# A change to a kernel

A Trainium2 kernel in Tile. Each change is traced through the code before it is run; then its result is given, and at the end why.

## The inputs

From the reference program:

~~~python
D_MODEL = 1024
BATCH = 1
SEQ = 1024
DEPTH = 1
EPS = 1e-6
D_FF = 2816
MLA_HEADS = 8
MLA_Q_RANK = 384
MLA_KV_RANK = 256
MLA_NOPE = 64
MLA_ROPE = 32
MLA_V = 64
MLA_THETA = 10000.0
MLA_WIDTH = MLA_HEADS * MLA_V
DIL_HEADS = 8
DIL_HEAD_DIM = 64
DIL_PATTERNS = ((128, 1), (512, 4), (2048, 16))
DIL_WIDTH = DIL_HEADS * DIL_HEAD_DIM
ROPE_THETA = 500000.0
ROPE_DIM = DIL_HEAD_DIM // 4
N_BRANCH = 2
Q_BLOCK = 128
NEG = -1e30
IN_SPLITS = (MLA_Q_RANK, MLA_KV_RANK, MLA_ROPE, DIL_WIDTH, DIL_WIDTH, DIL_WIDTH, N_BRANCH * D_MODEL)
IN_DIM = int(sum(IN_SPLITS))
kernel_name = 'hybrid_mla_dilated_macaron_block'
_drawn_inputs = setup_inputs
def setup_inputs(seed: int = 0) -> dict:
    key = jax.random.key(seed)
    ks = iter(jax.random.split(key, 32))
    def w(shape, fan_in):
        return jax.random.normal(next(ks), (DEPTH,) + shape, jnp.float32) * (fan_in ** -0.5)
    def gain(n):
        return 1.0 + 0.05 * jax.random.normal(next(ks), (DEPTH, n), jnp.float32)
    x = jax.random.normal(next(ks), (BATCH, SEQ, D_MODEL), jnp.float32)
    offset = jax.random.randint(next(ks), (BATCH, 1), 0, 4096, dtype=jnp.int32)
    positions = (offset + jnp.arange(SEQ, dtype=jnp.int32)[None, :]).astype(jnp.int32)
    return {
        'x': x,
        'positions': positions,
        'ffn1_pre_g': gain(D_MODEL),
        'ffn1_post_g': gain(D_MODEL),
        'ffn1_w_gate': w((D_MODEL, D_FF), D_MODEL),
        'ffn1_w_up': w((D_MODEL, D_FF), D_MODEL),
        'ffn1_w_down': w((D_FF, D_MODEL), D_FF),
        'mix_pre_g': gain(D_MODEL),
        'w_in': w((D_MODEL, IN_DIM), D_MODEL),
        'b_gate': 0.1 * jax.random.normal(next(ks), (DEPTH, N_BRANCH * D_MODEL), jnp.float32),
        'q_norm_g': gain(MLA_Q_RANK),
        'w_uq': w((MLA_Q_RANK, MLA_HEADS * (MLA_NOPE + MLA_ROPE)), MLA_Q_RANK),
        'kv_norm_g': gain(MLA_KV_RANK),
        'w_uk': w((MLA_KV_RANK, MLA_HEADS * MLA_NOPE), MLA_KV_RANK),
        'w_uv': w((MLA_KV_RANK, MLA_HEADS * MLA_V), MLA_KV_RANK),
        'w_branch_a': w((MLA_WIDTH, D_MODEL), MLA_WIDTH),
        'w_branch_b': w((DIL_WIDTH, D_MODEL), DIL_WIDTH),
        'w_out': w((D_MODEL, D_MODEL), D_MODEL),
        'mix_post_g': gain(D_MODEL),
        'ffn2_pre_g': gain(D_MODEL),
        'ffn2_post_g': gain(D_MODEL),
        'ffn2_w_gate': w((D_MODEL, D_FF), D_MODEL),
        'ffn2_w_up': w((D_MODEL, D_FF), D_MODEL),
        'ffn2_w_down': w((D_FF, D_MODEL), D_FF),
    }
def setup_inputs(seed=0):
    import zlib
    import numpy as np
    out = dict(_drawn_inputs(seed))
    spreads = {}
    factors = {'q_norm_g': 2.949, 'ffn2_post_g': 3.734}
    for name, (base, spread) in spreads.items():
        noise = np.random.default_rng([zlib.crc32(name.encode()), seed]).standard_normal(out[name].shape)
        drawn = base * np.exp(spread * noise) if base else spread * noise
        out[name] = __import__('jax').numpy.asarray(drawn.astype(out[name].dtype))
    for name, factor in factors.items():
        out[name] = (out[name] * factor).astype(out[name].dtype)
    return out
~~~

## The kernel

This version passes the check below. Parts that the changes do not touch are left out, as marked.

~~~python
import heapq
import math
import numpy as np
import concourse.bass as bass
import concourse.tile as tile
from concourse import mybir
F32 = mybir.dt.float32
F32R = mybir.dt.float32r
I32 = mybir.dt.int32
AF = mybir.ActivationFunctionType
ALU = mybir.AluOpType
AX = mybir.AxisListType
S = 1024
D = 1024
DFF = 2816
P = 128
NT = S // P
NK = D // P
EPS = 1e-6
NEG = -1e30
MAGIC = 12582912.0
C_ID = 0
C_B1 = C_ID + 128
C_B23 = C_B1 + 3 * 256
C_SEL = C_B23 + 2 * 256
C_SELT = C_SEL + 4 * 128
C_MJ = C_SELT + 4 * 128
C_INV = C_MJ + 4
C_END = C_INV + 24
def _parts(v, n, bits=12):
    r = []
    for _ in range(n - 1):
        e = math.floor(math.log2(abs(v))) - (bits - 1)
        q = math.trunc(v / 2.0**e) * 2.0**e
        r.append(q)
        v -= q
    r.append(v)
    return r
# ... lines 39 to 43 left out
    def cut(v, n):
        r = []
        for _ in range(n):
            f = float(v)
            if f == 0.0:
                r.append(0.0)
                continue
            e = math.floor(math.log2(abs(f))) - 11
            q = math.trunc(f / 2.0**e) * 2.0**e
            r.append(q)
            v -= decimal.Decimal(q)
        return r
    def residue(n):
        v = decimal.Decimal(n)
        return v - two_pi * (v / two_pi).to_integral_value()
# ... lines 59 to 84 left out
GATES_FROM = 5
class Event:
    def __init__(self, n=1):
        self.left, self.waiting = n, []
class Tokens:
    def __init__(self, n):
        self.free, self.waiting = n, []
class Plan:
    LAG = 0.2
    def __init__(self):
        self.now, self.seq = 0.0, 0
        self.heap, self.busy, self.queue = [], {}, {}
        self.alive = set()
    def _at(self, t, fn):
        self.seq += 1
        heapq.heappush(self.heap, (t, self.seq, fn))
    def spawn(self, gen, rank=5):
        self.alive.add(gen)
        self._at(self.now, lambda: self._step(gen, rank))
    def set(self, ev):
        ev.left -= 1
        if ev.left == 0:
            for fn in ev.waiting:
                self._at(self.now, fn)
            ev.waiting = []
    def release(self, tok, n=1):
        tok.free += n
        while tok.free > 0 and tok.waiting:
            tok.free -= 1
            self._at(self.now, heapq.heappop(tok.waiting)[2])
    def _step(self, gen, rank):
        while True:
            try:
                w = next(gen)
            except StopIteration:
                self.alive.discard(gen)
                return
            go = lambda: self._step(gen, rank)
            if isinstance(w, Event):
                if w.left <= 0:
                    continue
                w.waiting.append(go)
            elif isinstance(w, Tokens):
                if w.free > 0:
                    w.free -= 1
                    continue
                self.seq += 1
                heapq.heappush(w.waiting, (rank, self.seq, go))
            elif isinstance(w, tuple):
                self.seq += 1
                heapq.heappush(self.queue.setdefault(w[0], []), (rank, self.seq, w, go))
                self._serve(w[0])
            else:
                self._at(self.now + w, go)
            return
    def _serve(self, eng):
        q = self.queue.get(eng)
        if not q or self.busy.get(eng, 0.0) > self.now:
            return
        _, _, (_, dur, write), go = heapq.heappop(q)
        write()
        end = self.now + dur
        self.busy[eng] = end
        self._at(end, lambda: self._serve(eng))
        self._at(end + (2.0 if eng == "dma" else self.LAG), go)
    def run(self):
        while self.heap:
            self.now, _, fn = heapq.heappop(self.heap)
            fn()
        stuck = [(g.__name__, g.gi_frame.f_lineno) for g in self.alive]
        assert not stuck, f"processes wait for ever: {stuck}"
def build(tc, a, consts, out, dbg=None):
    from contextlib import ExitStack
    with ExitStack() as es:
        _build(tc, es, a, consts, out, dbg)
def _build(tc, es, a, consts, out, dbg):
    nc = tc.nc
    sb = es.enter_context(tc.tile_pool(name="sb", bufs=1))
    pp = es.enter_context(tc.tile_pool(name="pp", bufs=1, space=bass.MemoryType.PSUM))
    dr = es.enter_context(tc.tile_pool(name="dr", bufs=1, space=bass.MemoryType.DRAM))
    V, A, G, T = nc.vector, nc.scalar, nc.gpsimd, nc.tensor
# ... lines 166 to 168 left out
    NU = 30
    cnt = [0]
    def nm(s):
        cnt[0] += 1
        return f"{s}_{cnt[0]}"
    def slot(shape, dt=F32, name="u"):
        return sb.tile(shape, dt, tag="u", bufs=NU, name=nm(name))
    def half_slot(shape, dt=F32, name="t"):
        return sb.tile(shape, dt, tag="t", bufs=4, name=nm(name))
    def small(shape, dt=F32, name="m", bufs=4):
        return sb.tile(shape, dt, tag=f"m_{name}", bufs=bufs, name=nm(name))
    def two_banks():
        return pp.tile([P, 2, 512], F32, tag="s", bufs=2, name=nm("s"))
    def bank():
        return pp.tile([P, 512], F32, tag="b", bufs=4, name=nm("b"))
    def keep(shape, dt=F32, name="c"):
        return sb.tile(shape, dt, tag=name, name=name)
    S2 = Tokens(2)
    B1 = Tokens(4)
    def pe(cols, fn):
        return ("pe", cols / 2400.0, fn)
    def act(n, fn):
        return ("act", 0.1 + n * 0.00085, fn)
    def dve(n, fn):
        return ("dve", 0.07 + n * 0.00105, fn)
    def dve2(n, fn):
        return ("dve", 0.07 + n * 0.00058, fn)
    def pool(n, fn):
        return ("pool", 0.15 + n * 0.0021, fn)
    def dma(kb, fn):
        return ("dma", kb / 350.0, fn)
    def mm(o, terms):
        n = len(terms)
        for i, (l, r) in enumerate(terms):
            T.matmul(o, l, r, start=(i == 0), stop=(i == n - 1))
    def three(ah, al, bh, bl):
        return [(ah, bh), (ah, bl), (al, bh)]
# ... lines 206 to 209 left out
    V.memset(neg_half, -0.5)
    def rstd_steps(ssq, n, box):
        def write():
            v = small([P, 1], name="var")
            G.tensor_scalar(v, ssq, 1.0 / n, EPS, op0=ALU.mult, op1=ALU.add)
            r = small([P, 1], name="rstd")
            G.tensor_tensor(r, v, neg_half, op=ALU.pow)
            box.append(r)
        yield ("pool", 0.85, write)
    def row_bcast(src, n, name):
        t = slot([P, n], name=name)
        load(t, src[0:1, :].broadcast_to([P, n]))
        return t
    class XT:
        def __init__(self):
            self.h, self.l = [None, None], [None, None]
            self.ready = [Event() for _ in range(NT)]
        def half(self, hf):
            if self.h[hf] is None:
                self.h[hf] = sb.tile([P, NK, 512], F32R, tag="xh", bufs=2, name=nm("xh"))
                self.l[hf] = sb.tile([P, NK, 512], F32R, tag="xl", bufs=2, name=nm("xl"))
            return self.h[hf], self.l[hf]
    def transpose_split(src, hi, lo, n=4, rows=P):
        yield B1
        box = []
        def tr():
            b = bank()
            for i in range(n):
                T.transpose(b[:rows, i * P : (i + 1) * P], src(i), ident)
            box.append(b[:rows, : n * P].rearrange("p (n c) -> p n c", c=P))
        yield pe(n * 256, tr)
        yield act(n * P, lambda: A.copy(hi, box[0]))
        yield dve(n * P, lambda: V.tensor_sub(lo, box[0], hi))
        plan.release(B1)
    def prenorm(src, g, X, t, rank):
        bx, rs = [], []
        def sq():
            xn = slot([P, D], name="xn")
            ssq = small([P, 1], name="ssq")
            A.activation(xn, src, AF.Square, accum_out=ssq)
            bx.extend((xn, ssq))
        yield act(D + 100, sq)
        yield from rstd_steps(bx[1], D, rs)
        xn = bx[0]
        yield dve(D, lambda: V.scalar_tensor_tensor(xn, src, rs[0], g(), op0=ALU.mult, op1=ALU.mult))
        hf, j = divmod(t, 4)
        xh, xl = X.half(hf)
        done = Event(2)
        def part(kb):
            yield from transpose_split(
                lambda i: xn[:, (4 * kb + i) * P : (4 * kb + i + 1) * P],
                xh[:, 4 * kb : 4 * kb + 4, j * P : (j + 1) * P],
                xl[:, 4 * kb : 4 * kb + 4, j * P : (j + 1) * P],
            )
            plan.set(done)
        for kb in range(2):
            spawn(part(kb), rank)
        yield done
        plan.set(X.ready[t])
    def postnorm(y, g, res_src, dst, t, box):
        bx, rs = [], []
        def ld():
            res = slot([P, D], name="res")
            load(res, res_src[t * P : (t + 1) * P, :])
            box.append(res)
        yield dma(512, ld)
        res = box[0]
        def sq():
            junk = slot([P, D], name="junk")
            ssq = small([P, 1], name="ssq")
            A.activation(junk, y, AF.Square, accum_out=ssq)
            bx.append(ssq)
        yield act(D + 100, sq)
        yield from rstd_steps(bx[0], D, rs)
        yield dve(D, lambda: V.scalar_tensor_tensor(y, y, rs[0], g(), op0=ALU.mult, op1=ALU.mult))
        yield dve(D, lambda: V.tensor_add(res, res, y))
        spawn(iter([dma(512, lambda: load(dst[t * P : (t + 1) * P, :], res))]), 3)
    def raw_tile(w, r0, nk, c0, n):
        t = slot([P, nk, n], name="raw")
        load(t, w[r0 : r0 + nk * P, c0 : c0 + n].rearrange("(k p) c -> p k c", p=P))
        return t
    def split(src, hi, lo, n):
        yield act(n, lambda: A.copy(hi, src))
        yield pool(n, lambda: G.tensor_sub(lo, src, hi))
    class Box:
        pass
    def run_now(fn):
        fn()
        return
        yield
    NB = DFF // 256
    def ffn(X, wg, wu, wd, post, started=None):
        raw_tok, wd_raw_tok = Tokens(4), Tokens(1)
        w_tok, wd_tok, hid_tok = Tokens(3), Tokens(2), Tokens(3)
        ws = {(b, c, m): (Box(), Event()) for b in range(NB) for c in range(2) for m in range(2)}
        wds = {(b, c): (Box(), Event()) for b in range(NB) for c in range(2)}
        hid = {(b, c): (Box(), [Event(), Event()]) for b in range(NB) for c in range(2)}
        acc = [None] * NT
        last_done = Event()
        def prep_gu():
            yield 2.0
            for b in range(NB):
                raws = []
                got = Event(4)
                def one(m, kh):
                    yield raw_tok
                    bx = []
                    yield dma(512, lambda: bx.append(raw_tile((wg, wu)[m], 512 * kh, 4, 256 * b, 256)))
                    raws.append((m, kh, bx[0]))
                    plan.set(got)
                for m in range(2):
                    for kh in range(2):
                        yield from one(m, kh)
                rm = {(m, kh): r for m, kh, r in raws}
                for c in range(2):
                    for m in range(2):
                        yield w_tok
                        bx, ev = ws[b, c, m]
                        wh = slot([P, NK, P], F32R, "wh")
                        wl = slot([P, NK, P], F32R, "wl")
                        bx.w = (wh, wl)
                        for kh in range(2):
                            ks = slice(4 * kh, 4 * kh + 4)
                            yield from split(rm[m, kh][:, :, c * P : (c + 1) * P], wh[:, ks, :], wl[:, ks, :], 512)
                        plan.set(ev)
                plan.release(raw_tok, 4)
        def prep_d():
            for b in range(NB):
                for c in range(2):
                    yield wd_raw_tok
# ... lines 340 to 343 left out
                    def ld():
                        r = slot([P, D], name="rawd")
                        load(r, wd[(2 * b + c) * P : (2 * b + c + 1) * P, :])
                        rb.append(r)
                    yield dma(512, ld)
                    yield wd_tok
                    bx.h, bx.l = slot([P, D], F32R, "wdh"), slot([P, D], F32R, "wdl")
                    yield from split(rb[0], bx.h, bx.l, D)
# ... lines 352 to 357 left out
            bx = Box()
            def silu():
                bx.sg = half_slot([P, 512], name="sg")
                A.activation(bx.sg, ps[:, 0, :], AF.Silu)
            yield act(512, silu)
            def mul():
                V.tensor_mul(bx.sg, ps[:, 1, :], bx.sg)
            yield dve(512, mul)
            plan.release(S2)
            yield act(512, lambda: A.copy(hb.h[:, cs], bx.sg))
            yield dve(512, lambda: V.tensor_sub(hb.l[:, cs], bx.sg, hb.h[:, cs]))
            plan.set(ev[hf])
        def gu():
            for b in range(NB):
                order = [(c, hf) for c in range(2) for hf in range(2)]
                if b == NB - 1:
                    plan.release(w_tok)
                    order = [(c, hf) for hf in range(2) for c in range(2)]
                for c, hf in order:
                    hb = hid[b, c][0]
                    for t in range(4 * hf, 4 * hf + 4):
                        yield X.ready[t]
                    if not hasattr(hb, "h"):
                        yield hid_tok
                        hb.h, hb.l = slot([P, S], F32R, "hh"), slot([P, S], F32R, "hl")
                    yield S2
                    bs = Box()
                    for m in range(2):
                        wb, ev = ws[b, c, m]
                        yield ev
                        def write():
                            if m == 0:
                                bs.ps = two_banks()
                            wh, wl = wb.w
                            terms = []
                            for k in range(NK):
                                terms += three(wh[:, k, :], wl[:, k, :], X.h[hf][:, k, :], X.l[hf][:, k, :])
                            mm(bs.ps[:, m, :], terms)
                        yield pe(24 * 512, write)
                        if hf == 1:
                            plan.release(w_tok)
                    spawn(epi(b, c, hf, bs), 2)
        def evac(b, t, n, ps, ev):
            ns = slice(512 * n, 512 * n + 512)
            if b == 0:
                if acc[t] is None:
                    acc[t] = slot([P, D], name="acc")
                yield act(512, lambda: A.copy(acc[t][:, ns], ps))
            else:
                yield dve(512, lambda: V.tensor_add(acc[t][:, ns], acc[t][:, ns], ps))
            plan.release(B1)
            plan.set(ev)
        def finish(t, ev):
            yield ev
            yield from post(acc[t], t)
        def down():
            yield rot_ready
            for b in range(NB):
                for c in range(2):
                    yield wds[b, c][1]
                for t in range(NT):
                    if t % 4 == 0:
                        for c in range(2):
                            yield hid[b, c][1][t // 4]
                    if t == 4 and b == NB - 1 and started is not None:
                        plan.set(started)
                    ev = Event(2)
                    ts = slice(t * P, (t + 1) * P)
                    for n in range(2):
                        ns = slice(512 * n, 512 * n + 512)
                        yield B1
                        bs = Box()
                        def write():
                            bs.ps = bank()
                            terms = []
                            for c in range(2):
                                hb, wb = hid[b, c][0], wds[b, c][0]
                                terms += three(hb.h[:, ts], hb.l[:, ts], wb.h[:, ns], wb.l[:, ns])
                            mm(bs.ps, terms)
                        yield pe(6 * 512, write)
                        spawn(evac(b, t, n, bs.ps, ev), 1)
                    if b == NB - 1:
                        spawn(finish(t, ev), 3)
                plan.release(hid_tok, 2)
                plan.release(wd_tok, 2)
            plan.set(last_done)
        spawn(prep_gu(), 4)
# ... lines 445 to 448 left out
    h1 = dr.tile([S, D], F32, name="h1")
    h2 = dr.tile([S, D], F32, name="h2")
    qn_d = dr.tile([S, 768], F32, name="qn_d")
    kv_d = dr.tile([S, 1024], F32, name="kv_d")
    dq_d = dr.tile([S, 512], F32, name="dq_d")
    dk_d = dr.tile([S, 512], F32, name="dk_d")
    dv_d = dr.tile([S, 512], F32, name="dv_d")
    lg_d = dr.tile([2 * D, S], F32, name="lg_d")
    oa_d = dr.tile([512, S], F32, name="oa_d")
    ob_d = dr.tile([512, S], F32, name="ob_d")
    w_in = a["w_in"]
    X1, Xm, X2 = XT(), XT(), XT()
    gb = {}
    def gain(key, src, n, factor=None):
        def fetch():
            t = slot([P, n], name=key)
            load(t, src[0:1, :].broadcast_to([P, n]))
            gb[key] = t
        yield dma(512, fetch)
        if factor is not None:
            yield dve2(n, lambda: V.tensor_scalar(gb[key], gb[key], factor, None, op0=ALU.mult))
    def begin():
        def one(t):
            bx = []
            def ld():
                xt = slot([P, D], name="x")
                load(xt, a["x"][t * P : (t + 1) * P, :])
                bx.append(xt)
            yield dma(512, ld)
            yield from prenorm(bx[0], lambda: gb["g1"], X1, t, 3)
        spawn(one(0), 0)
        yield 0.01
        spawn(gain("g1", a["ffn1_pre_g"], D), 0)
        for t in range(1, 4):
            spawn(one(t), 1)
        yield 6.0
        for t in range(4, NT):
            spawn(one(t), 5)
    spawn(begin(), 0)
    tail1 = Event()
    norm_tok = Tokens(2)
    def post1(y, t):
        if t == 0:
            yield from gain("p1", a["ffn1_post_g"], D, 0.5)
            yield from gain("gm", a["mix_pre_g"], D)
        yield norm_tok
        bx = []
        yield from postnorm(y, lambda: gb["p1"], a["x"], h1, t, bx)
        yield from prenorm(bx[0], lambda: gb["gm"], Xm, t, 3)
        plan.release(norm_tok)
    mj = cst[:, P : P + 4]
    inv = cst[:, P + 4 : P + 28]
    shp = [P, NT, 24]
    ct = keep(shp, F32, "ct")
    st = keep(shp, F32, "st")
    nst = keep(shp, F32, "nst")
    rot_ready = Event()
    def tables():
        yield X1.ready[NT - 1]
        def fetch():
            load(cst[:, P:], consts[:, C_MJ:C_END])
            posi = keep([P, NT], I32, "posi")
            load(posi, a["positions"][0:1, :].rearrange("o (t p) -> p (o t)", p=P))
            bx.posi = posi
        bx = Box()
        yield dma(20, fetch)
        posf = keep([P, NT], F32, "posf")
        ang, k, dg, pr, pr2 = (slot(shp, name="rt") for _ in range(5))
        ops = []
        op = ops.append
        op(lambda: V.tensor_copy(posf, bx.posi))
        op(lambda: V.tensor_tensor(ang, posf[:, :, None].broadcast_to(shp), inv[:, None, :].broadcast_to(shp), op=ALU.mult))
        def wrap(v):
            op(lambda: V.tensor_scalar(k, v, 1.0 / (2.0 * math.pi), MAGIC, op0=ALU.mult, op1=ALU.add))
            op(lambda: V.tensor_scalar(k, k, MAGIC, None, op0=ALU.subtract))
            for q in TWO_PI:
                op(lambda q=q: V.scalar_tensor_tensor(v, k, -q, v, op0=ALU.mult, op1=ALU.add))
        for e, w, r in ((20, W20, pr), (8, W8, pr2)):
            big = 1.5 * 2.0 ** (23 + e)
            op(lambda big=big: V.tensor_scalar(dg, ang, big, None, op0=ALU.add))
            op(lambda big=big: V.tensor_scalar(dg, dg, big, None, op0=ALU.subtract))
            op(lambda: V.tensor_sub(ang, ang, dg))
            op(lambda e=e: V.tensor_scalar(dg, dg, 2.0**-e, None, op0=ALU.mult))
            op(lambda r=r, w=w: V.tensor_scalar(r, dg, w[0], None, op0=ALU.mult))
            wrap(r)
            op(lambda r=r, w=w: V.scalar_tensor_tensor(r, dg, w[1], r, op0=ALU.mult, op1=ALU.add))
            op(lambda r=r, w=w: V.scalar_tensor_tensor(r, dg, w[2], r, op0=ALU.mult, op1=ALU.add))
        op(lambda: V.tensor_add(pr, pr, pr2))
        wrap(ang)
        op(lambda: V.tensor_add(ang, ang, pr))
        wrap(ang)
        for dst, shift in ((st, 0.0), (ct, math.pi / 2)):
            if shift:
                op(lambda: V.tensor_scalar(ang, ang, shift, None, op0=ALU.add))
                wrap(ang)
            op(lambda: V.tensor_scalar(k, ang, 3.1415925, -3.1415925, op0=ALU.min, op1=ALU.max))
            op(lambda dst=dst: A.activation(dst, k, AF.Sin))
        op(lambda: V.tensor_scalar(nst, st, -1.0, None, op0=ALU.mult))
        for fn in ops:
            yield dve(192, fn)
        plan.set(rot_ready)
    spawn(tables(), 4)
    ffn1_done = ffn(X1, a["ffn1_w_gate"], a["ffn1_w_up"], a["ffn1_w_down"], post1, tail1)
    def rope(x, t, o, f):
        hh = x.shape[1]
        cs = ct[:, t, o : o + f]
        sn, ns = st[:, t, o : o + f], nst[:, t, o : o + f]
        bc = [P, hh, f]
        def write():
            u = small([P, hh, 2, f], name="ru", bufs=2)
            w = small([P, hh, 2, f], name="rw", bufs=2)
            G.tensor_tensor(u, x, cs[:, None, None, :].broadcast_to([P, hh, 2, f]), op=ALU.mult)
            G.tensor_tensor(w[:, :, 0, :], x[:, :, 1, :], ns[:, None, :].broadcast_to(bc), op=ALU.mult)
            G.tensor_tensor(w[:, :, 1, :], x[:, :, 0, :], sn[:, None, :].broadcast_to(bc), op=ALU.mult)
            G.tensor_tensor(x, u, w, op=ALU.add)
        yield ("pool", 0.6 + hh * f * 6 * 0.0021, write)
    proj_tok = Tokens(2)
    proj_raw = Tokens(2)
    dil_ready = Event(6)
    gate_ready = [Event(4) for _ in range(8)]
# ... lines 569 to 571 left out
    def filler_weights(gi):
        bx = fill[gi]
# ... lines 574 to 578 left out
        for c in range(2):
            yield proj_tok
            if gi < 6:
                wh, wl = slot([P, 4, 256], F32R, "wh"), slot([P, 4, 256], F32R, "wl")
                yield from split(rs[c], wh, wl, 1024)
                plan.release(proj_raw)
            else:
                wh, wl = slot([P, NK, P], F32R, "wh"), slot([P, NK, P], F32R, "wl")
                for kh in range(2):
# ... lines 588 to 593 left out
    def dil_projection(gi, turn, nxt):
        which, part = divmod(gi, 2)
        dst = (dq_d, dk_d, dv_d)[which]
        bx = fill[gi]
        yield turn
        for e in bx.ev:
            yield e
        done = Event(NT)
        def evac(t, ps):
            ob = []
            def cp():
                o = half_slot([P, 256], name="pj")
                if which == 0:
                    A.mul(o, ps[:, :256], 0.125)
                else:
                    A.copy(o, ps[:, :256])
                ob.append(o)
# ... lines 611 to 613 left out
            if which < 2:
                yield rot_ready
                yield from rope(
                    o.rearrange("p (h e) -> p h e", e=64)[:, :, 0:16].rearrange("p h (two f) -> p h two f", two=2),
# ... lines 618 to 620 left out
            plan.set(done)
        for t in range(NT):
            yield Xm.ready[t]
            yield B1
            hf, j = divmod(t, 4)
            js = slice(j * P, (j + 1) * P)
            bs = Box()
            def write():
                bs.ps = bank()
                terms = []
                for k in range(NK):
                    wh, wl = bx.w[k // 4]
                    terms += three(Xm.h[hf][:, k, js], Xm.l[hf][:, k, js], wh[:, k % 4, :], wl[:, k % 4, :])
                mm(bs.ps[:, :256], terms)
            yield pe(24 * 256, write)
# ... lines 636 to 640 left out
    def gate_projection(gi, turn, nxt):
        bx = fill[6 + gi]
        def evac(c, hf, ps):
            ob = []
            def cp():
                o = half_slot([P, 512], name="lg")
                A.copy(o, ps)
                ob.append(o)
            yield act(512, cp)
            plan.release(B1)
            r0 = 256 * gi + P * c
            yield dma(256, lambda: load(lg_d[r0 : r0 + P, 512 * hf : 512 * hf + 512], ob[0]))
            plan.set(gate_ready[gi])
        yield turn
        for c in range(2):
            yield bx.ev[c]
            for hf in range(2):
                yield B1
                bs = Box()
                def write(part):
                    wh, wl = bx.w[c]
                    if part == 0:
                        bs.ps = bank()
                    n = 0
                    k = part
                    for l, r in three(wh[:, k, :], wl[:, k, :], Xm.h[hf][:, k, :], Xm.l[hf][:, k, :]):
                        T.matmul(bs.ps, l, r, start=(part == 0 and n == 0), stop=(part == 7 and n == 2))
                        n += 1
# ... lines 669 to 673 left out
    def filler_prep():
        yield tail1
        for gi in range(14):
            if gi == 1:
                yield latent_on
                plan.release(proj_tok, 2)
            if gi == 6:
                yield gates_on
            yield from filler_weights(gi)
    def fillers():
        turns = [Event() for _ in range(15)]
        plan.set(turns[0])
        for gi in range(14):
            yield turns[gi]
            if gi < 6:
                spawn(dil_projection(gi, turns[gi], turns[gi + 1]), 7)
            else:
                spawn(gate_projection(gi - 6, turns[gi], turns[gi + 1]), 7)
    spawn(filler_prep(), 7)
    latent_on = Event()
    mla_half, gates_on = Event(), Event()
    pd_tok = Tokens(0)
    spawn(fillers(), 7)
    kr = keep([P, NT, 32], F32, "kr")
    cth, ctl = [], []
    ct_ready = [Event(5), Event(5)]
    kv_stored = Event(NT)
    def latent():
        yield ffn1_done
        gq = sb.tile([P, 640], F32, tag="gq", name="gq")
        def lg():
            load(gq[:, 0:384], a["q_norm_g"][0:1, :].broadcast_to([P, 384]))
            load(gq[:, 384:640], a["kv_norm_g"][0:1, :].broadcast_to([P, 256]))
        yield dma(50, lg)
        cn_tok = Tokens(4)
        def compress(c0, n, wn, wide, chunks, c_first):
            ws = []
# ... lines 711 to 719 left out
            for _ in range(chunks):
                cth.append(slot([P, S], F32R, "cth"))
                ctl.append(slot([P, S], F32R, "ctl"))
            cns = [None] * NT
            cn_ready = [Event(4), Event(4)]
            def evac(t, ps):
                bx, rs = Box(), []
                def sq():
                    bx.cn = half_slot([P, n], name="cn")
                    bx.ssq = small([P, 1], name="ssq2")
                    A.activation(bx.cn, ps[:, :n], AF.Square, accum_out=bx.ssq)
                yield act(n + 100, sq)
                if wide > n:
                    yield act(32, lambda: A.copy(kr[:, t, :], ps[:, n:wide]))
                yield from rstd_steps(bx.ssq, n, rs)
                g = gq[:, c0 : c0 + n]
                yield dve(n, lambda: V.scalar_tensor_tensor(bx.cn, ps[:, :n], rs[0], g, op0=ALU.mult, op1=ALU.mult))
# ... lines 737 to 742 left out
            def turn(hf, c, ev):
                yield cn_ready[hf]
                hs = slice(512 * hf, 512 * hf + 512)
                yield from transpose_split(
                    lambda i: cns[4 * hf + i][:, c * P : (c + 1) * P],
                    cth[c_first + c][:, hs].rearrange("p (n c) -> p n c", c=P),
                    ctl[c_first + c][:, hs].rearrange("p (n c) -> p n c", c=P),
                )
                plan.set(ct_ready[hf])
                plan.set(ev)
            def free(ev):
                yield ev
                plan.release(cn_tok, 4)
# ... lines 756 to 763 left out
                    def write():
                        bs.ps = bank()
                        terms = []
                        for k in range(NK):
                            wh, wl = ws[k // wn]
                            terms += three(Xm.h[hf][:, k, js], Xm.l[hf][:, k, js], wh[:, k % wn, :], wl[:, k % wn, :])
                        mm(bs.ps[:, :wide], terms)
# ... lines 771 to 782 left out
            def ld():
                r = slot([P, 768], name="raw")
                load(r, a["w_uq"][c * P : (c + 1) * P, :])
                bx.append(r)
# ... lines 787 to 797 left out
        def evac_q(t, qt, n, ps, ev):
            ns = slice(384 * n, 384 * n + 384)
            yield act(384, lambda: A.mul(qt[:, ns], ps[:, :384], qscale))
            plan.release(B1)
            plan.set(ev)
        def evac_k(t, kt, n, ps, ev):
            yield act(512, lambda: A.copy(kt[:, 512 * n : 512 * n + 512], ps))
            plan.release(B1)
            plan.set(ev)
# ... lines 807 to 814 left out
            def st_():
                load(qn_d[ts, :], qt)
                load(kv_d[ts, :], kt)
# ... lines 818 to 831 left out
                def wq2():
                    bs.ps = bank()
                    ns = slice(384 * n, 384 * n + 384)
                    terms = []
                    for c in range(3):
                        wh, wl = wuq[c]
                        terms += three(cth[c][:, ts], ctl[c][:, ts], wh[:, ns], wl[:, ns])
                    mm(bs.ps[:, :384], terms)
# ... lines 840 to 844 left out
                def wk2():
                    bs.ps = bank()
                    terms = []
                    for c in range(2):
                        wh, wl = wkv[n]
                        terms += three(cth[3 + c][:, ts], ctl[3 + c][:, ts], wh[:, c, :], wl[:, c, :])
                    mm(bs.ps, terms)
# ... lines 852 to 861 left out
            def ld():
                bx.n = slot([P, NT, 96], name="nat")
                if which == 0:
                    load(bx.n, qn_d[:, 96 * h : 96 * h + 96].rearrange("(t p) c -> p t c", p=P))
                else:
                    load(bx.n[:, :, 0:64], kv_d[:, 64 * h : 64 * h + 64].rearrange("(t p) c -> p t c", p=P))
                    G.tensor_copy(bx.n[:, :, 64:96], kr)
# ... lines 869 to 883 left out
        def ldv():
            hb.vn = half_slot([P, NT, 64], name="vn")
            load(hb.vn, kv_d[:, 512 + 64 * h : 512 + 64 * h + 64].rearrange("(t p) c -> p t c", p=P))
# ... lines 887 to 896 left out
        bx = Box()
        yield S2
        def sc():
            bx.s = two_banks()
            for n in range(2):
                ns = slice(512 * n, 512 * n + 512)
                mm(bx.s[:, n, :], three(hb.qT[0][:96, ts], hb.qT[1][:96, ts], hb.kT[0][:96, ns], hb.kT[1][:96, ns]))
        yield pe(6 * 512, sc)
        sf = bx.s.rearrange("p n c -> p (n c)")
        def mxr():
            bx.negm = small([P, 1], name="negm")
            V.tensor_reduce(bx.negm, sf, axis=AX.X, op=ALU.max, negate=True)
        yield dve(S, mxr)
        def ex():
            bx.p = slot([P, S], name="p")
            bx.den = small([P, 1], name="den")
            A.activation(bx.p, sf, AF.Exp, bias=bx.negm, accum_out=bx.den)
        yield act(S + 100, ex)
        plan.release(S2)
        def rec():
            bx.rd = small([P, 1], name="rd")
            V.reciprocal(bx.rd, bx.den)
# ... lines 919 to 941 left out
        bx = Box()
        def pv(kb):
            if kb == 0:
                bx.po = bank()
            for k in range(4):
                for hl in range(2):
                    T.matmul(
                        bx.po[:, :256], hb.vv[:, 4 * kb + k, :], pb.pt[kb][hl][:, k, :],
                        start=(kb + k + hl == 0), stop=(kb == 1 and k == 3 and hl == 1),
                    )
# ... lines 952 to 957 left out
        def cp():
            bx.o = half_slot([64, 256], name="o")
            A.copy(bx.o, bx.po[64:128, :256])
# ... lines 961 to 969 left out
        ready = [Event() for _ in range(8)]
# ... lines 971 to 990 left out
            def fin(ev):
                yield ev
                plan.set(oa_done)
                if oa_done.left == 0:
                    plan.release(pd_tok)
# ... lines 996 to 1001 left out
        bx = Box()
        def ldq():
            bx.q = half_slot([P, NT, 64], name="qd")
            load(bx.q, dq_d[:, cs].rearrange("(t p) c -> p t c", p=P))
        def ldk():
            bx.k = slot([P, NT, 2, 64], name="kd")
            for i in range(2):
                load(bx.k[:, :, i], dk_d[:, cs].rearrange("(t p) c -> p t c", p=P))
# ... lines 1010 to 1017 left out
            def tr():
                b = bank()
                for j in range(4):
                    t = 4 * hf + j
                    if i == 0:
                        T.transpose(b[:64, j * P : (j + 1) * P], bx.q[:, t, :], ident)
                    else:
                        T.transpose(b[:, j * P : (j + 1) * P], bx.k[:, t].rearrange("p i c -> p (i c)"), ident)
                bb.append(b)
# ... lines 1027 to 1043 left out
            def ldv():
                vn = bx.v = half_slot([P, NT, 64], name="vd")
                if i == 0:
                    load(vn[:, 0:7, :], dv_d[64:960, cs].rearrange("(t p) c -> p t c", p=P))
                    load(vn[0:64, 7, :], dv_d[0:64, cs])
                    load(vn[64:128, 7, :], dv_d[960:1024, cs])
                else:
                    for c in range(4):
                        load(vn[:, 2 * c : 2 * c + 2, :], dv_d[:, cs].rearrange("(t p f) c -> p f t c", p=P, f=4)[:, c])
# ... lines 1053 to 1094 left out
            def ex():
                for n in (2 * m, 2 * m + 1):
                    w = hb.p[i][n // 4][:, n % 4, :]
                    A.activation(w, w, AF.Exp, bias=negm[:, i, n : n + 1], accum_out=dn[:, i, n : n + 1])
# ... lines 1099 to 1106 left out
        for i, src in ((0, mx), (1, dn)):
# ... lines 1108 to 1113 left out
        bx = Box()
        def ex1():
            bx.x = bank()
            mm(bx.x[:, 0:16], [(dc.sel[:, c, :], z[:, c].rearrange("p i n -> p (i n)")) for c in range(4)])
# ... lines 1118 to 1125 left out
        def comb():
            V.tensor_max(mall, mx[:, 0, :], zz[:, 0, :])
            V.tensor_sub(ee[:, 0, :], mx[:, 0, :], mall)
            V.tensor_sub(ee[:, 1, :], zz[:, 0, :], mall)
# ... lines 1130 to 1133 left out
        def comb2():
            V.tensor_mul(wden[:, 0, :], ee[:, 0, :], dn[:, 0, :])
            V.tensor_mul(wden[:, 1, :], ee[:, 1, :], zz[:, 1, :])
            V.tensor_add(rd, wden[:, 0, :], wden[:, 1, :])
            V.reciprocal(rd, rd)
            V.tensor_mul(ee, ee, rd[:, None, :].broadcast_to([P, 2, 8]))
# ... lines 1140 to 1142 left out
        def ex2():
            bx.y = bank()
            for c in range(4):
                T.matmul(bx.y[:, 8 * c : 8 * c + 8], dc.selt[:, c, :], ee[:, 1, :], start=True, stop=True)
# ... lines 1147 to 1149 left out
        def pick():
            V.tensor_tensor(
                za, bx.y[:, 0:32].rearrange("p (c j) -> p c j", j=4),
                mj[:, None, :].broadcast_to([P, 8, 4]), op=ALU.mult,
            )
            V.tensor_reduce(hb.a23, za, axis=AX.X, op=ALU.add)
# ... lines 1156 to 1158 left out
    def dil_out(h, hb):
        bx = Box()
        bx.pt = {}
        def turn(i, m, ev):
            def wgt():
                for u in range(2):
                    n = 2 * m + u
                    w = hb.p[i][n // 4][:, n % 4, :]
                    f = hb.ee[:, 0, n : n + 1] if i == 0 else hb.a23[:, n : n + 1]
                    V.tensor_scalar(w, w, f, None, op0=ALU.mult)
            yield dve2(512 + 100, wgt)
            def block(n):
                if i == 1:
                    return hb.p[1][m // 2][:, 2 * (m % 2) + n % 2, P * (n // 2) : P * (n // 2) + P]
                t = 2 * m + n // 2
                o = P * (n % 2)
                if (t == 0 and n % 2 == 1) or (t == 7 and n % 2 == 0):
                    o = 64
                return hb.p[0][t // 4][:, t % 4, o : o + P]
# ... lines 1178 to 1183 left out
        for i in (0, 1):
# ... lines 1185 to 1193 left out
            for hh in range(2):
                yield evs[hh]
                pt = bx.pt[i, hh]
                def pv():
# ... lines 1198 to 1211 left out
                    if hh == 0:
                        jobs = [(0, 64, 7, 0, 1)] + [(0, P, b, 2 * b + 1, 2) for b in range(3)] + [(0, P, 3, 7, 1)]
                    else:
                        jobs = [(0, P, 3, 0, 1)] + [(0, P, 4 + b, 2 * b + 1, 2) for b in range(3)] + [(64, P, 7, 7, 1)]
                    for hl in range(2):
                        for q, (r0, r1, vb, n0, n) in enumerate(jobs):
# ... lines 1218 to 1223 left out
                            )
                yield pe(2048 if i else 3600, pv)
            if i == 0:
                f1 = o.ps.rearrange("p n c -> p (n c)")
                yield act(S, lambda: A.copy(oT[:64, :], f1[64:128, :]))
                yield dve(S, lambda: V.tensor_add(oT[:64, :], f1[:64, :], oT[:64, :]))
            else:
                tb = slot([P, S], name="tb")
                f2 = o.ps.rearrange("p n (c l) -> p l (n c)", l=256)
# ... lines 1233 to 1238 left out
    def dilated():
        yield mla_half
        yield dil_ready
        def ld():
            sels = slot([P, 8, P], name="sels")
            load(sels, consts[:, C_SEL:C_MJ].rearrange("p (c n) -> p c n", c=8))
            dc.sel, dc.selt = sels[:, 0:4], sels[:, 4:8]
            dc.b1 = slot([P, 3, 256], name="b1")
            load(dc.b1, consts[:, C_B1:C_B23].rearrange("p (n c) -> p n c", c=256))
            dc.b23 = sb.tile([P, 2, 256], F32, tag="gq", name="b23")
            load(dc.b23, consts[:, C_B23:C_SEL].rearrange("p (n c) -> p n c", c=256))
# ... lines 1250 to 1252 left out
        sco = [[Event(), Event()] for _ in range(8)]
        set_tok = Tokens(1)
        def preps():
            for h in range(8):
                yield set_tok
                yield from dil_prep(h, hbs[h], pre[h])
        def scores():
            for h in range(8):
                yield pre[h][0]
                yield pd_tok
                yield from dil_score(h, hbs[h], sco[h], set_tok)
# ... lines 1264 to 1273 left out
    def merge():
        yield ob_done
        bg = keep([P, 16], F32, "bg")
        yield dma(10, lambda: load(bg, a["b_gate"][0:1, :].rearrange("o (c p) -> p (o c)", p=P)))
        m_tok, w_tok, wd_tok = Tokens(3), Tokens(2), Tokens(2)
        t_tok = Tokens(2)
        oev = [[Event(2), Event(2)] for _ in range(2)]
        blocks = [(hf, b) for hf in range(2) for b in range(4)]
# ... lines 1282 to 1284 left out
        def take(hf, br, i):
            hs = slice(512 * hf, 512 * hf + 512)
            bx = []
            def ld():
                xh, xl = Xo.half(hf)
                r = slot([P, 2, 512], name="ro")
                load(r, (oa_d, ob_d)[br][256 * i : 256 * i + 256, hs].rearrange("(k p) c -> p k c", p=P))
                bx.extend((r, xh, xl))
            yield dma(512, ld)
            k0 = 4 * br + 2 * i
            yield from split(bx[0], bx[1][:, k0 : k0 + 2, :], bx[2][:, k0 : k0 + 2, :], 1024)
            plan.set(oev[hf][br])
        def takes():
            for hf in range(2):
                for br in range(2):
                    for i in range(2):
                        yield from take(hf, br, i)
        def prep_w():
            for hf, dd in blocks:
# ... lines 1304 to 1306 left out
                for c in range(2):
                    yield w_tok
                    wh, wl = slot([P, NK, P], F32R, "wh"), slot([P, NK, P], F32R, "wl")
                    for br in range(2):
# ... lines 1311 to 1315 left out
        def prep_out():
            for hf, dd in blocks:
                for c in range(2):
                    k = 2 * dd + c
                    yield wd_tok
                    rb = []
                    def ld():
                        r = slot([P, D], name="rawo")
                        load(r, a["w_out"][k * P : (k + 1) * P, :])
                        rb.append(r)
# ... lines 1326 to 1335 left out
                def ld():
                    g_ = half_slot([P, 512], name="ga")
                    load(g_, lg_d[D * br + P * c : D * br + P * c + P, hs])
                    ga.append(g_)
# ... lines 1340 to 1351 left out
        def branches():
            for hf, dd in blocks:
                for c in (2 * dd, 2 * dd + 1):
# ... lines 1355 to 1363 left out
                    def write():
                        bs.ps = two_banks()
                        wh, wl = wb.w
                        for br in range(2):
                            terms = []
                            for k in range(4 * br, 4 * br + 4):
                                terms += three(wh[:, k, :], wl[:, k, :], Xo.h[hf][:, k, :], Xo.l[hf][:, k, :])
                            mm(bs.ps[:, br, :], terms)
                    yield pe(24 * 512, write)
                    plan.set(done)
                    plan.release(w_tok)
        def evac(acc, first, ns, ps, ev):
            if first:
                yield act(512, lambda: A.copy(acc[:, ns], ps))
            else:
                yield dve(512, lambda: V.tensor_add(acc[:, ns], acc[:, ns], ps))
            plan.release(B1)
            plan.set(ev)
        def tail(y, t, ev):
            yield ev
            yield norm_tok
            bx = []
            yield from postnorm(y, lambda: gb["pm"], h1, h2, t, bx)
            yield from prenorm(bx[0], lambda: gb["g2"], X2, t, 3)
            plan.release(norm_tok)
        def outproj():
            acc = [None] * NT
            yield mts[0, 0][1]
            yield from gain("pm", a["mix_post_g"], D)
            yield from gain("g2", a["ffn2_pre_g"], D)
            for hf, dd in blocks:
                for c in (2 * dd, 2 * dd + 1):
                    yield mts[hf, c][1]
                    yield wod[hf, c][1]
                if hf == 1 and dd == 1:
                    plan.set(out_started)
                for j in range(4):
                    t = 4 * hf + j
                    js = slice(j * P, (j + 1) * P)
                    ev = Event(2)
                    if dd == 0:
                        acc[t] = slot([P, D], name="y")
                    for n in range(2):
                        ns = slice(512 * n, 512 * n + 512)
                        yield B1
                        bs = Box()
                        def write():
                            bs.ps = bank()
                            terms = []
                            for c in (2 * dd, 2 * dd + 1):
                                m, w = mts[hf, c][0].t, wod[hf, c][0]
                                terms += three(m[:, 0, js], m[:, 1, js], w.h[:, ns], w.l[:, ns])
                            mm(bs.ps, terms)
                        yield pe(6 * 512, write)
                        spawn(evac(acc[t], dd == 0, ns, bs.ps, ev), 2)
                    if dd == 3:
                        spawn(tail(acc[t], t, ev), 3)
                plan.release(m_tok, 2)
                plan.release(wd_tok, 2)
        spawn(takes(), 4)
        spawn(prep_w(), 5)
        spawn(prep_out(), 6)
        spawn(branches(), 6)
        spawn(outproj(), 5)
    spawn(merge(), 5)
    def post2(y, t):
        if t == 0:
            yield from gain("p2", a["ffn2_post_g"], D, 0.5)
        yield from postnorm(y, lambda: gb["p2"], h2, out, t, [])
    def second():
        yield out_started
        ffn(X2, a["ffn2_w_gate"], a["ffn2_w_up"], a["ffn2_w_down"], post2)
    spawn(second(), 5)
    plan.run()
    if dbg is not None:
        for nme, src in dict(h1=h1, h2=h2, qn=qn_d, kv=kv_d, dq=dq_d, dk=dk_d, dv=dv_d, lg=lg_d, oa=oa_d, ob=ob_d).items():
            if nme in dbg:
                load(dbg[nme], src)
_INS = [
    "x", "positions", "ffn1_pre_g", "ffn1_post_g", "ffn1_w_gate", "ffn1_w_up", "ffn1_w_down",
    "mix_pre_g", "w_in", "b_gate", "q_norm_g", "w_uq", "kv_norm_g", "w_uk", "w_uv",
    "w_branch_a", "w_branch_b", "w_out", "mix_post_g",
    "ffn2_pre_g", "ffn2_post_g", "ffn2_w_gate", "ffn2_w_up", "ffn2_w_down",
]
def kernel(**inputs):
    import concourse.bacc as bacc
    from concourse.bass_utils import run_bass_kernel_spmd
    nc = bacc.Bacc("TRN2", target_bir_lowering=False, num_devices=1)
    arrays, aps = {}, {}
    for name in _INS:
        v = np.ascontiguousarray(inputs[name])
        v = v.reshape(v.shape[1:]) if v.ndim == 3 else v
        arrays[f"in_{name}_dram"] = v
        aps[name] = nc.dram_tensor(f"in_{name}_dram", v.shape, mybir.dt.from_np(v.dtype), kind="ExternalInput").ap()
    cst = _constants()
    arrays["in_consts_dram"] = cst
    consts = nc.dram_tensor("in_consts_dram", cst.shape, F32, kind="ExternalInput").ap()
    out = nc.dram_tensor("out_0_dram", (S, D), F32, kind="ExternalOutput").ap()
# ... lines 1462 to 1466 left out
~~~

## The check

Each version is built for the chip and then run in the instruction-level simulator with its race detector on. The run must end, and the outputs must be finite and agree with the reference within bounds. A version can fail by a data race, a semaphore race, a deadlock, NaN or inf, wrong values, a read of memory that it has not written, or a refusal by the build. The simulator fills memory that was never written with NaN and refuses most reads of bytes that still belong to an earlier tile. Tile gives a tile its slot at its first write; tiles of one tag take their slots in the order in which the code first writes them, while other ready work may be reordered; a deadlock over slots is found when the kernel is built.

## Change 1, to the kernel above

~~~diff
--- before.py
+++ after.py
@@ -241,13 +241,13 @@
         yield act(n * P, lambda: A.copy(hi, box[0]))
         yield dve(n * P, lambda: V.tensor_sub(lo, box[0], hi))
         plan.release(B1)
-    def prenorm(src, g, X, t, rank):
+    def prenorm(src, g, X, t, rank, xn=None):
         bx, rs = [], []
         def sq():
-            xn = slot([P, D], name="xn")
+            sq_ = slot([P, D], name="xn") if xn is None else xn
             ssq = small([P, 1], name="ssq")
-            A.activation(xn, src, AF.Square, accum_out=ssq)
-            bx.extend((xn, ssq))
+            A.activation(sq_, src, AF.Square, accum_out=ssq)
+            bx.extend((sq_, ssq))
         yield act(D + 100, sq)
         yield from rstd_steps(bx[1], D, rs)
         xn = bx[0]
@@ -275,10 +275,11 @@
         yield dma(512, ld)
         res = box[0]
         def sq():
-            junk = slot([P, D], name="junk")
+            xn = slot([P, D], name="xn")
             ssq = small([P, 1], name="ssq")
-            A.activation(junk, y, AF.Square, accum_out=ssq)
+            A.activation(xn, y, AF.Square, accum_out=ssq)
             bx.append(ssq)
+            box.append(xn)
         yield act(D + 100, sq)
         yield from rstd_steps(bx[0], D, rs)
         yield dve(D, lambda: V.scalar_tensor_tensor(y, y, rs[0], g(), op0=ALU.mult, op1=ALU.mult))
@@ -298,9 +299,9 @@
         return
         yield
     NB = DFF // 256
-    def ffn(X, wg, wu, wd, post, started=None):
+    def ffn(X, wg, wu, wd, post, first, started=None):
         raw_tok, wd_raw_tok = Tokens(4), Tokens(1)
-        w_tok, wd_tok, hid_tok = Tokens(3), Tokens(2), Tokens(3)
+        w_tok, wd_tok, hid_tok = Tokens(4), Tokens(2), Tokens(3)
         ws = {(b, c, m): (Box(), Event()) for b in range(NB) for c in range(2) for m in range(2)}
         wds = {(b, c): (Box(), Event()) for b in range(NB) for c in range(2)}
         hid = {(b, c): (Box(), [Event(), Event()]) for b in range(NB) for c in range(2)}
@@ -317,6 +318,8 @@
                     yield dma(512, lambda: bx.append(raw_tile((wg, wu)[m], 512 * kh, 4, 256 * b, 256)))
                     raws.append((m, kh, bx[0]))
                     plan.set(got)
+                if b == 1:
+                    yield w_tok
                 for m in range(2):
                     for kh in range(2):
                         yield from one(m, kh)
@@ -370,9 +373,10 @@
         def gu():
             for b in range(NB):
                 order = [(c, hf) for c in range(2) for hf in range(2)]
+                if b in (0, NB - 1):
+                    order = [(c, hf) for hf in range(2) for c in range(2)]
                 if b == NB - 1:
                     plan.release(w_tok)
-                    order = [(c, hf) for hf in range(2) for c in range(2)]
                 for c, hf in order:
                     hb = hid[b, c][0]
                     for t in range(4 * hf, 4 * hf + 4):
@@ -411,7 +415,7 @@
             yield ev
             yield from post(acc[t], t)
         def down():
-            yield rot_ready
+            yield first
             for b in range(NB):
                 for c in range(2):
                     yield wds[b, c][1]
@@ -494,7 +498,7 @@
         yield norm_tok
         bx = []
         yield from postnorm(y, lambda: gb["p1"], a["x"], h1, t, bx)
-        yield from prenorm(bx[0], lambda: gb["gm"], Xm, t, 3)
+        yield from prenorm(bx[0], lambda: gb["gm"], Xm, t, 3, bx[1])
         plan.release(norm_tok)
     mj = cst[:, P : P + 4]
     inv = cst[:, P + 4 : P + 28]
@@ -548,7 +552,7 @@
             yield dve(192, fn)
         plan.set(rot_ready)
     spawn(tables(), 4)
-    ffn1_done = ffn(X1, a["ffn1_w_gate"], a["ffn1_w_up"], a["ffn1_w_down"], post1, tail1)
+    ffn1_done = ffn(X1, a["ffn1_w_gate"], a["ffn1_w_up"], a["ffn1_w_down"], post1, rot_ready, tail1)
     def rope(x, t, o, f):
         hh = x.shape[1]
         cs = ct[:, t, o : o + f]
@@ -1384,7 +1388,7 @@
             yield norm_tok
             bx = []
             yield from postnorm(y, lambda: gb["pm"], h1, h2, t, bx)
-            yield from prenorm(bx[0], lambda: gb["g2"], X2, t, 3)
+            yield from prenorm(bx[0], lambda: gb["g2"], X2, t, 3, bx[1])
             plan.release(norm_tok)
         def outproj():
             acc = [None] * NT
@@ -1432,7 +1436,7 @@
         yield from postnorm(y, lambda: gb["p2"], h2, out, t, [])
     def second():
         yield out_started
-        ffn(X2, a["ffn2_w_gate"], a["ffn2_w_up"], a["ffn2_w_down"], post2)
+        ffn(X2, a["ffn2_w_gate"], a["ffn2_w_up"], a["ffn2_w_down"], post2, X2.ready[NT - 1])
     spawn(second(), 5)
     plan.run()
     if dbg is not None:
~~~

### Trace

1. The hunks, in order.
- H1, `prenorm`: new argument `xn=None`; `sq` writes the Square into `sq_`, either a fresh tag "u" slot or the tile passed in. Shape [P, D] fp32.
- H2, `postnorm`: the "junk" slot is named "xn" and appended to `box`, so `box` is `[res, xn]`.
- H3, `ffn`: new argument `first`; `w_tok` goes from 3 to 4.
- H4, `prep_gu`: one extra `yield w_tok` at `b == 1`, before the raw loads.
- H5, `gu`: block 0 takes the hf-outer order; the release at `NB - 1` stays. Touches `hid_tok`, `w_tok`, `S2`, tag "s".
- H6, `down`: waits on `first` instead of `rot_ready`.
- H7 and H9, `post1` and `tail`: pass `bx[1]` to `prenorm`.
- H8: the first `ffn` gets `first = rot_ready`.
- H10: the second `ffn` gets `first = X2.ready[7]`.
No PSUM shape, engine or semaphore is written by hand in any hunk.

2. H1, name binding. Is `xn` in `sq` the argument when it runs? `xn = bx[0]` rebinds it only after `sq` has been served and `rstd_steps` has passed. With `None` (the calls in `begin`) a slot is taken as before; otherwise `bx[0]` is the passed tile. The later lambda and `part` read the rebound name, which is the right tile in both cases.

3. H2, H7, H9, the reused tile. `ld` appends `res` first and `sq` appends second, so `bx[1]` is the Square scratch. Its accesses: ACT write in `postnorm`, ACT write in `prenorm`, DVE write by `scalar_tensor_tensor(xn, src, ...)`, PE transposes. Every byte is written before the transposes read. It is one tile, so Tile tracks the WAW and RAW edges. `src` is `res`, a different tile, so there is no overlap with the store to `h1`. `post2` passes `[]`; the extra append is unread. The effect on tag "u": one allocation fewer per token tile, and the scratch lives longer.

4. H8. Positional order is `post, first, started`: `post1, rot_ready, tail1` binds as before, leaving `down` of the first FFN unchanged.

5. H3 to H5, `w_tok` by hand. Block 0 acquires four pairs, (c0,m0), (c0,m1), (c1,m0), (c1,m1): 4 to 0. New order: (0,hf0), (1,hf0), (0,hf1), (1,hf1). All four pairs are needed before any `if hf == 1: plan.release(w_tok)`, which is why 4 is required, and 4 exist. Releases come at the third and fourth entries, two each. The first goes to the extra `yield w_tok` at b = 1, leaving three for (c0,m0), (c0,m1), (c1,m0) of block 1. In block 1, (0,hf1) releases two, and (c1,m1) proceeds. Blocks 1 to 9 thus run with three in circulation, as before. At b = 10 the release restores four for the hf-outer order. Acquired: 44 + 1; supplied: 4 + 44 + 1. No token cycle here.

6. `hid_tok` is 3. Block 0 takes two (c0 at entry one, c1 at entry two), block 1 c0 takes the third, block 1 c1 waits on `plan.release(hid_tok, 2)` at the end of `down` block 0. In the second FFN that needs `X2.ready[7]`. Does `X2.ready[7]` depend on FFN 2 in the plan? It is set in `tail` through `prenorm`, which needs `norm_tok` and `B1`; FFN 2 holds no `B1` until `down` starts, and `gu` uses `S2`. Block 0 hf1 already waits for `X.ready[4..7]`, and `down` waits for `hid[0, c][1][0]`. The plan-level wait closes: the assert on stuck processes is not hit by these printed lines. Lines of `prep_d` and `epi` are partly left out.

7. Data in the reordered block 0. Each (c, hf) group writes `bs.ps[:, m, :]` in a fresh `two_banks()` with `start` on the first term, one bank per m. `epi` writes `hb.h[:, cs]` per half; `down` reads `hb.h[:, ts]` for t 0 to 3 after event `[0]` and t 4 to 7 after `[1]`. Both columns halves are written before being read in either order, so values are unchanged.

8. Slots of tag "u", NU = 30, first FFN, block 0. Is the peak above 30? Live: raws 4, wh/wl 8 (was 6), hh/hl 4, `prep_d` up to rawd 1 + wdh/wdl 4, `g1` 1. That is 22. `spawn(one(t), 5)` for t = 4 to 7 carries no token: x and xn add up to 8, reaching 30, less raws freed as splits finish. x and xn are released by `prenorm`, which besides `g1` and its own xn slot, both counted above, needs `small` tiles, PSUM banks and the "xh"/"xl" tags; none of these waits on FFN tiles. The five "rt" tiles come after `X1.ready[7]`, when x, xn and g1 are done: 21 + 5 = 26. The raws of block 1 are now delayed by H4, which lowers pressure in that window.

9. Second FFN, block 0, overlapping `outproj`. `out_started` fires at hf = 1, dd = 1. Live then, among others: `acc` y for t 4 to 7 is 4, `pm` and `g2` 2, `wd_tok` pairs 4, `m_tok` tiles up to 3 (their allocation is left out), branch weights up to 4, tails 2 × (res, xn) = 4, down from 6. These come to 21. FFN 2 adds raws 4, wh/wl 8, hh/hl 4 and up to 5 from `prep_d`: the unconstrained sum of these is 42, above 30. These entries overcount, since tails of hf 0 end and branch weights drain, but the timing is not computable from printed lines.

10. What happens past 30? A slot is given at first write, and tag "u" tiles are first written in code order. In the old order, `gu` stopped after (0,hf0) until `X2.ready[4..7]`, holding at most 6 weight tiles and 2 hid tiles, and raws stayed 4 because (c1,m1) could not split. In the new order the fourth pair splits, the 4 raws become free and H4 blocks their reload, and hh/hl for c1 appear. Held across the wait: old 4 + 6 + 2 = 12; new 0 + 8 + 4 = 12, with a short peak of 4 + 8 + 2 = 14 during the last split, which frees itself. These tiles are released only after the tails of t 4 to 7, which need their own slots. The long-held count is equal, and tails need one slot fewer each. H10 also keeps the `acc` tiles of FFN 2 from being allocated before the tails end. The standing demand does not grow.

11. H10, dropped wait. `rot_ready` was long set by then, so nothing is lost; the new wait only delays `down`.

12. Weighing. No new operand, engine or shape appears; tokens balance (step 5); no read precedes its write (steps 3, 7). The remaining risk is a slot deadlock at build in tag "u" during the FFN 2 overlap, which cannot be summed exactly; step 10 finds the held count level at 12 and the tails lighter. The riskiest new access is the reuse of `bx[1]`, closed by the full write `V.scalar_tensor_tensor(xn, src, rs[0], g(), ...)` before the transposes. The forecast is a pass, with deadlock the main alternative.

Verdict before the run: it passes the check (chance of passing: 66 in 100).

### Result

The version passed the check.

## Why change 1 passed

A near version deadlocked:

~~~text
DeadlockException: Deadlock detected!
Tile acc_2708_15702 (needed by I-15703, InstTensorCopy from kernel.py::409) is waiting for a slot of tag 'u' of pool 'sb' (bufs=30); all of that tag's slots are held by acc_2691_15614, acc_2703_15678, g2_2436_14238, hh_2630_15231, hh_2674_15494, hl_2631_15232, hl_2675_15495, mt_2652_15341, pm_2433_14226, rawd_2686_15578, rawo_2701_15669, wdh_2678_15526, wdh_2682_15565, wdl_2679_15527, wdl_2683_15566, wh_2655_15345, wh_2662_15390, wh_2667_15437, wh_2670_15454, wl_2656_15346, wl_2663_15391, wl_2668_15438, wl_2671_15455, woh_2697_15655, woh_2705_15692, wol_2698_15656, y_2581_14990, y_2586_15014,  [cut]
[cut]
~~~

From that version to this one:

~~~diff
--- before.py
+++ after.py
@@ -300,5 +300,5 @@
         yield
     NB = DFF // 256
-    def ffn(X, wg, wu, wd, post, started=None):
+    def ffn(X, wg, wu, wd, post, first, started=None):
         raw_tok, wd_raw_tok = Tokens(4), Tokens(1)
         w_tok, wd_tok, hid_tok = Tokens(4), Tokens(2), Tokens(3)
@@ -416,5 +416,5 @@
             yield from post(acc[t], t)
         def down():
-            yield rot_ready
+            yield first
             for b in range(NB):
                 for c in range(2):
@@ -553,5 +553,5 @@
         plan.set(rot_ready)
     spawn(tables(), 4)
-    ffn1_done = ffn(X1, a["ffn1_w_gate"], a["ffn1_w_up"], a["ffn1_w_down"], post1, tail1)
+    ffn1_done = ffn(X1, a["ffn1_w_gate"], a["ffn1_w_up"], a["ffn1_w_down"], post1, rot_ready, tail1)
     def rope(x, t, o, f):
         hh = x.shape[1]
@@ -1437,5 +1437,5 @@
     def second():
         yield out_started
-        ffn(X2, a["ffn2_w_gate"], a["ffn2_w_up"], a["ffn2_w_down"], post2)
+        ffn(X2, a["ffn2_w_gate"], a["ffn2_w_up"], a["ffn2_w_down"], post2, X2.ready[NT - 1])
     spawn(second(), 5)
     plan.run()
~~~

The weak place is tag "u" (`NU = 30`) while the second FFN overlaps `outproj`. The rule comes from the check: a tile gets its slot at its first write, tiles of one tag are first written in code order, and a slot deadlock is found at build.

The near version kept `yield rot_ready` in `down`, an event long set by then. Once `hid[0, c][1][0]` is set, `down` starts and `evac` runs `acc[t] = slot([P, D], name="acc")`. With block 0 now hf-outer, both hf 0 events arrive before `X2.ready[4..7]`. In the earlier passing kernel, (c1, hf0) came after (c0, hf1), which waits on those events, and that order protected the same line.

The message shows `acc_2708_15702` waiting while two `acc`, eight `wh`/`wl`, four `hh`/`hl`, four `wdh`/`wdl`, `pm`, `g2`, `mt`, `woh`, `wol` and `y` tiles hold slots. An `acc` tile is freed only after the last block and its `post`. The list is cut, so the full cycle is likely rather than shown: the remaining `outproj` and `tail` tiles queue behind `acc`.

Here `yield first` with `X2.ready[NT - 1]` keeps every `acc` behind the last tile's `prenorm`. Timing on a chip: not run.

The trace in hindsight. Step 10 decided it: it notes that H10 keeps the `acc` tiles back, though as an aside after the 12-against-12 count. That count is false: the two `m = 0` raws have their last read in the (c1,m0) split and are then freed, so of the tiles it counts the old order held 2 + 6 + 2 = 10 against 12 now, and the last split peaks at 12, not 14. On the tiles that step 10 counts, the standing demand grows by two even with H10, and step 12 repeats the error in "level at 12". Steps 9, 10 and 12 also overstate the saving in the tails: `junk` had only its one write and was freed before `xn` was taken, so a tail held two of these slots at a time before as well; the change saves an allocation, not a held slot. Step 11 is true in "only delays `down`" but misses what the delay does: it keeps up to four `acc` tiles (t 0 to 3) out of tag "u", and without it the build deadlocks. Step 12 named `bx[1]` as the riskiest new access; the slot pressure, which it gave as the remaining risk, was the larger risk. Steps 6, 8 and 9 rested on left-out lines of `prep_d`, `epi` and the `mt` allocation. The pass settles the tag "u" doubt of steps 8 to 10 for this build.

To carry over. When a loop reorder lets a stage's input events fire earlier, find which wait used to hold back its long-lived tiles, and count that tag's slots while the previous phase still needs to allocate.
